# A change to a kernel

A Trainium2 kernel in Tile. Each change is traced through the code before it is run; then its result is given, and at the end why.

## The inputs

From the reference program:

~~~python
D_MODEL = 1024
BATCH = 1
SEQ = 256
DEPTH = 2
N_META = 16
HG_HEADS = 8
HG_DK = 128
HG_DV = D_MODEL // HG_HEADS
HG_DIM_K = HG_HEADS * HG_DK
HG_DIM_V = HG_HEADS * HG_DV
CHUNK = 16
PAD_FRONT = (-N_META) % CHUNK
CONV_DIM = D_MODEL
CONV_WIDTH = 31
D_FF = 2816
N_EXPERTS = 8
TOP_K = 2
D_FF_EXPERT = 3584
N_DENSE = (DEPTH + 1) // 2
N_MOE = DEPTH // 2
DN_ALPHA = (2 * DEPTH) ** 0.25
DN_BETA = (8 * DEPTH) ** -0.25
LN_EPS = 1e-5
RMS_EPS = 1e-6
OFF_Q = 0
OFF_F = OFF_Q + HG_DIM_K
OFF_I = OFF_F + HG_DIM_K
OFF_OG = OFF_I + HG_DIM_V
OFF_CV = OFF_OG + HG_DIM_V
OFF_CG = OFF_CV + CONV_DIM
OFF_GA = OFF_CG + CONV_DIM
OFF_GB = OFF_GA + D_MODEL
IN_COLS = OFF_GB + D_MODEL
kernel_name = "hgrn2_conformer_gated_moe_deepnorm"
~~~

The reference program's inputs, by name, type and shape:

~~~text
x: float32 [1, 256, 1024]
meta_tokens: float32 [16, 1024]
ln_in_g: float32 [1024]
ln_in_b: float32 [1024]
w_in: float32 [2, 1024, 8192]
lower_bounds: float32 [2, 1024]
hg_norm_g: float32 [2, 1024]
w_hg_out: float32 [2, 1024, 1024]
conv_w: float32 [2, 31, 1024]
conv_b: float32 [2, 1024]
conv_ln_g: float32 [2, 1024]
conv_ln_b: float32 [2, 1024]
w_conv_out: float32 [2, 1024, 1024]
w_out: float32 [2, 1024, 1024]
ln1_g: float32 [2, 1024]
ln1_b: float32 [2, 1024]
ffn_w_gate: float32 [1, 1024, 2816]
ffn_w_up: float32 [1, 1024, 2816]
ffn_w_down: float32 [1, 2816, 1024]
moe_router: float32 [1, 1024, 8]
moe_w_gate: float32 [1, 8, 1024, 3584]
moe_w_up: float32 [1, 8, 1024, 3584]
moe_w_down: float32 [1, 8, 3584, 1024]
ln2_g: float32 [2, 1024]
ln2_b: float32 [2, 1024]
~~~

## The kernel

This version passes the check below. Parts that the changes do not touch are left out, as marked.

~~~python
from contextlib import ExitStack
import concourse.bass as bass
import concourse.tile as tile
from concourse import mybir
from concourse.masks import make_identity
F32 = mybir.dt.float32
F32R = mybir.dt.float32r
I32 = mybir.dt.int32
U8 = mybir.dt.uint8
AF = mybir.ActivationFunctionType
ALU = mybir.AluOpType
AX = mybir.AxisListType
PSUM = bass.MemoryType.PSUM
P = 128
D = 1024
KB = D // P
NM = 16
S = 256
T = NM + S
NH = 8
TAPS = 31
PADL = TAPS - 1
FF = 2816
NE = 8
FFE = 3584
ALPHA = 4.0 ** 0.25
LN_EPS = 1e-5
# ... lines 28 to 33 stand in the diff
MID = 3
BP = (2, 3, 3, 4)
ORD = (0, 0), (0, 1), (1, 0)
FIRST = NE - 1
ORDER = [0, 2, 3, 4, 5, 6, 7]
WIDE = [0] * 21 + [1] * 21
G23, GSL, GW = (0, 4), (2, 3), (3, 1)
LATE = 3
CUT = 768
WARM = 22, 4, 11, 14, 13
VECS = ["lower_bounds", "hg_norm_g", "conv_b", "conv_ln_g", "conv_ln_b",
        "ln1_g", "ln1_b", "ln2_g", "ln2_b"]
def f32(ap):
    return ap.bitcast(F32)
class Halves:
    def __init__(self, tiles):
        self.t = tiles
    def blk(self, b, lo=0, hi=None):
        t = self.t[b // 4]
        return t[:, b % 4, lo:t.shape[2] if hi is None else hi]
# ... lines 54 to 65 left out
class Tables:
    LOG, SIG, SILU = "natural_log_exp_and_others", "sigmoid_and_others", "silu_and_others"
    SETS = {AF.Exp: (LOG,), AF.Ln: (LOG,), AF.Sigmoid: (SIG,), AF.Silu: (SILU,), AF.Tanh: (SILU, SIG)}
# ... lines 69 to 75 left out
    def activation(self, out, in_, func, **k):
        self.need(func)
        return self.eng.activation(out, in_, func, **k)
class Trunk:
    def __init__(self, ctx, tc, I, out):
        self.ctx, self.tc, self.nc, self.I, self.out = ctx, tc, tc.nc, I, out
# ... lines 82 to 85 left out
        self.hs = pool("halves", 17)
# ... lines 87 to 90 left out
        self.ps = pool("psum", 3, space=PSUM)
# ... lines 92 to 94 left out
        self.stream, self.fill, self.pend = [], [], []
        self.t_pe = self.t_dve = 0.0
        self.V = Priced(self.nc.vector, self)
        self.A = Tables(self.nc.scalar)
    def name(self, s="t"):
        self.n += 1
        return f"{s}{self.n}"
    def half(self, n, dt=F32, nm="hs", k=4):
        return self.hs.tile([P, k, n], dt, tag="hs", name=self.name(nm))
    def wide(self, n):
        return self.hs.tile([P, 4, n], F32, tag="wide", name=self.name("wide"), bufs=2)
    def halves(self, n, dt=F32, nm="hs"):
        return Halves([self.half(n, dt, nm), self.half(n, dt, nm)])
    def tmp(self, shape, dt=F32):
        return self.tp.tile(shape, dt, tag="tmp", name=self.name("tmp"))
    def mm(self, shape=(P, 512)):
        return self.ps.tile(list(shape), F32, tag="mm", name=self.name("mm"))
    def ca(self, shape=(P, 512)):
        return self.pc.tile(list(shape), F32, tag="ca", name=self.name("ca"))
    def st(self, shape=(P, 512)):
        return self.pst.tile(list(shape), F32, tag="st", name=self.name("st"))
    def warm(self, n):
        ps = self.ca((P, P))
        for _ in range(n):
# ... lines 119 to 121 left out
    def pump(self):
        for _ in range(1 if self.fill else 2):
            if self.stream:
                try:
                    next(self.stream[0])
                except StopIteration:
                    self.stream.pop(0)
        self.t_dve = max(self.t_dve, self.t_pe - 6.0)
        while self.fill and self.t_dve < self.t_pe - 2.0:
            try:
                next(self.fill[0])
            except StopIteration:
                self.fill.pop(0)
    def drain(self):
        while self.stream:
            try:
                next(self.stream[0])
            except StopIteration:
                self.stream.pop(0)
    def finish_fill(self):
        while self.fill:
            try:
                next(self.fill[0])
            except StopIteration:
                self.fill.pop(0)
    def flush(self):
        pend, self.pend = self.pend, []
        for f in pend:
            f()
    def split_half(self, hi, lo, src):
        self.A.activation(hi, src, AF.Copy, scale=0.5)
        self.V.scalar_tensor_tensor(lo, src, 0.5, f32(hi), op0=ALU.mult, op1=ALU.subtract)
    def split(self, hi, lo, src, eng=None):
        self.A.activation(hi, src, AF.Copy)
        (eng or self.V).tensor_tensor(lo, src, f32(hi), op=ALU.subtract)
    def plan(self):
        I = self.I
        u = []
        def piece(w, a, b, c0):
            u.append(w[a:b, c0:c0 + CW].rearrange("(k p) n -> p k n", p=P))
# ... lines 162 to 168 left out
        def layer(l):
            wi = I["w_in"][l]
            mat = {n: (wi, i * D) for i, n in enumerate(["Q", "F", "I", "OG", "CV", "CG", "GA", "GB"])}
            mat["CO"], mat["HO"], mat["WO"] = [(I[n][l], 0) for n in ("w_conv_out", "w_hg_out", "w_out")]
            at = lambda n, j: (mat[n][0], mat[n][1] + j * CW)
# ... lines 174 to 177 left out
            while order:
# ... lines 179 to 197 left out
    def load_ahead(self, upto):
        while len(self.loaded) < min(upto, len(self.units)):
            src = self.units[len(self.loaded)]
            src = src() if callable(src) else src
            if self.in_hs(len(self.loaded)):
                t = self.hs.tile([P, GR], F32, tag="hs", name=self.name("raw"))
# ... lines 204 to 220 left out
            hi = self.wp.tile([P, GR], F32R, tag="whi", name=self.name("whi"))
            lo = self.wp.tile([P, GR], F32R, tag="wlo", name=self.name("wlo"))
# ... lines 223 to 241 left out
    def take(self, n):
        i = self.used
        self.used += n
        self.prep(self.used)
        return [(hi[:, k, :], lo[:, k, :]) for hi, lo in self.ready[i:i + n] for k in range(hi.shape[1])]
    def gemm(self, x, lo, n, evac, psums=None, start=True, stop=True, kmap=None, kouter=False, before=None):
# ... lines 248 to 251 left out
        ps = psums or [self.mm((P, n)) for _ in range(2)]
        its = [(i, c) for i in range(k) for c in range(2)] if kouter else [(i, c) for c in range(2) for i in range(k)]
        for j, (i, c) in enumerate(its):
# ... lines 255 to 258 left out
            first, last = start and i == 0, stop and i == k - 1
# ... lines 260 to 271 left out
    def gemm_both(self, x, n, evacs, other, before=None):
        nc = self.nc
        ps = [[f((P, n)) for _ in range(2)] for f in (self.mm, other)]
        for i in range(KB):
# ... lines 276 to 280 left out
            for part, y in ORD:
                for u in range(2):
                    for c in range(2):
                        first, last = i == 0 and (part, y) == ORD[0], i == KB - 1 and (part, y) == ORD[2]
# ... lines 285 to 294 left out
    def consts(self):
        nc, cp, I = self.nc, self.cp, self.I
        self.ident = cp.tile([P, P], F32, name="ident")
# ... lines 298 to 306 left out
        nc.gpsimd.iota(a, pattern=[[1, P]], base=0, channel_multiplier=0)
        nc.gpsimd.iota(b, pattern=[[0, P]], base=0, channel_multiplier=1)
# ... lines 309 to 326 left out
    def params(self):
        nc, cp, I = self.nc, self.cp, self.I
        first = self.tmp([2 * KB, P])
        for i, nm in enumerate(("ln_in_g", "ln_in_b")):
            nc.scalar.dma_start(first[i * KB:(i + 1) * KB], I[nm].rearrange("(b p) -> b p", p=P))
        raw = self.hs.tile([P, 5, P], F32, tag="hs", name="params")
# ... lines 333 to 404 left out
        nc, I = self.nc, self.I
# ... lines 406 to 408 left out
            t = self.hs.tile([P, D], F32, tag="hs", name=self.name("xt"))
# ... lines 410 to 417 left out
        (last, _, k), (t0, _, _), (t1, _, _) = self.xt
# ... lines 419 to 425 left out
        self.A.activation(t0, t0, AF.Identity, scale=rs0, bias=nm)
# ... lines 427 to 430 left out
        pt = self.st()
# ... lines 432 to 451 left out
    def norm_sums(self, s, r, first, eng=None):
# ... lines 453 to 472 left out
        self.A.activation(v, v, AF.Ln, bias=self.eps[:, 0:1])
        self.A.activation(rs, v, AF.Exp, scale=-0.5)
# ... lines 475 to 481 left out
    def post_norm(self, r, s, g, b):
# ... lines 483 to 502 left out
        self.A.activation(v, v, AF.Ln, bias=self.eps[:, 0:1])
        self.A.activation(rs, v, AF.Exp, scale=-0.5)
        for i in range(1, ahead):
            shift(i)
        low = []
# ... lines 508 to 525 left out
        self.A.activation(r.blk(i), f32(h[0].blk(i)), AF.Copy, scale=ALPHA)
# ... lines 527 to 529 left out
        self.V.tensor_tensor(x, x, ps, op=ALU.add)
        if b < KB - 1:
            self.norm_sums(s, x, b == 0)
    def conv(self, l, u, ready, s, t0, n, out):
        nc = self.nc
        cw = self.cw[l]
        for j in range(4):
# ... lines 537 to 540 left out
            for tap in range(TAPS):
                for c in range(2):
                    b = 2 * j + c
                    src = u.blk(b, t0 + tap, t0 + tap + n)
# ... lines 545 to 555 left out
        for _ in range(2):
# ... lines 557 to 573 left out
    def forget(self, l, j, f, k):
        def evac(i, ps):
            ff, kk = f[:, (2 * j + i) % 4, :], k[:, (2 * j + i) % 4, :]
            self.A.activation(ff, ps, AF.Sigmoid)
            self.A.activation(kk, ps, AF.Sigmoid, scale=-1.0)
            if l:
                lb, om = self.lb[:, 2 * j + i:2 * j + i + 1], self.omlb[:, 2 * j + i:2 * j + i + 1]
                self.A.activation(ff, ff, AF.Identity, scale=om, bias=lb)
                self.A.activation(kk, kk, AF.Copy, scale=om)
        return evac
    def values(self, i, ps, j):
# ... lines 585 to 588 left out
        def turn():
            pt = self.ca()
            for b in range(2):
                nc.tensor.transpose(pt[:, b * P:(b + 1) * P], self.vals[i][:, b * P:(b + 1) * P], self.ident)
            self.A.activation(self.v[:, :, 2 * j + i, :], pt[:, :S].rearrange("p (b v) -> p b v", b=2), AF.Copy)
            if a == 3:
                self.pend.append(turn_tail)
# ... lines 596 to 600 left out
    def attention(self, hf, f, k, q):
# ... lines 602 to 604 left out
        banks = {}
# ... lines 606 to 609 left out
        def products(h, r=1):
            b = banks[h, r] = []
            p = self.ca()
            n = P - h if h >= 8 else P
            at = 0
            for w in (slice(0, P), slice(P, S)):
                d = p[:n, at:at + 2 * P].rearrange("p (a n) -> p a n", a=4)
                qw = runs(q, w, h, r)
                for i in range(4):
                    nc.tensor.matmul(d[:, i, :], k[:, i, w.start:w.start + n], qw[:, i], start=True, stop=True)
                at += 2 * P
                b.append(d)
                self.t_pe += 0.8
            if h <= 8:
                d = self.ca((P, 2 * NM))[:4 * NM]
                nc.tensor.matmul(d, kt.rearrange("p a t -> p (a t)"), runs(q, slice(S, T), h, r), start=True, stop=True)
                b.append(d.rearrange("p (a n) -> p a n", a=4))
                self.t_pe += 0.2
# ... lines 628 to 642 left out
        def join(h):
            def parts(x):
# ... lines 645 to 649 left out
            last = lambda x: x[:, :, h - 1:h] if h <= 8 else x[:, :, :, h - 1:h]
            (fl, fr), (kl, _), (_, qr) = parts(f), parts(k), parts(q)
            fl, fr = last(fl), last(fr)
# ... lines 653 to 675 left out
        hs = (1, 2, 4, 8, 16, 32, 64)
        even, odd = [lambda x, r=r: x.rearrange("p a (m r) -> p a m r", r=2)[:, :, :, r] for r in range(2)]
        def times(x, y):
            V.tensor_tensor(x, x, y, op=ALU.mult)
# ... lines 680 to 730 left out
    def mixer(self, l, h, before=None, residual=None):
# ... lines 732 to 742 left out
        sg = {}
# ... lines 744 to 827 left out
    def ffn(self, h):
# ... lines 829 to 832 left out
        hid = Halves(gh), Halves(gl)
# ... lines 834 to 867 left out
    def spread_rows(self, *names):
# ... lines 869 to 874 left out
        def part(r, dst):
# ... lines 876 to 881 left out
    def router_weights(self):
# ... lines 883 to 887 left out
        part = cp.tile([P, 2, NE], F32, name="rwp")
# ... lines 889 to 898 left out
        res += [self.hs.tile([P, D], F32, tag="wide", name=self.name("res"), bufs=2) for _ in range(2)]
# ... lines 900 to 908 left out
    def out_proj1(self, mx, res):
        nc = self.nc
        st = self.cp.tile([P, 2, 4, 6], F32, name="st1")
        lt = [self.st((P, NE)) for _ in range(2)]
        self.logit = self.cp.tile([P, 2, NE], F32, name="logit")
        def logits(j):
            pt = self.ca((P, 2, 2, P))
            for i in range(2):
                for tt in range(2):
                    k = 2 * j + i
                    nc.tensor.transpose(pt[:, i, tt, :], res[tt][:, k * P:(k + 1) * P], self.ident)
            t = self.tmp([P, 2, S])
            self.A.activation(t, pt.rearrange("p i t n -> p i (t n)"), AF.Copy)
            def f():
                for i in range(2):
                    k = 2 * j + i
                    for tt in range(2):
                        nc.tensor.matmul(lt[tt], t[:, i, tt * P:(tt + 1) * P], self.rw[:, 0, k, :], start=k == 0, stop=k == KB - 1)
            return f
        late = []
        for j in range(4):
            w = self.take(2)
            ps = [self.mm((P, CW)) for _ in range(2)]
            def products(k, tt):
                a = mx[0].blk(k, tt * P, (tt + 1) * P), mx[1].blk(k, tt * P, (tt + 1) * P)
                nc.tensor.matmul(ps[tt], a[0], w[k][0], start=k == 0, stop=False)
                nc.tensor.matmul(ps[tt], a[0], w[k][1], start=False, stop=False)
                nc.tensor.matmul(ps[tt], a[1], w[k][0], start=False, stop=k == KB - 1)
            if j == 0:
                for k in range(KB):
                    for tt in range(2):
                        products(k, tt)
            for tt in range(2):
                for k in range(KB if j else 0):
                    products(k, tt)
                v = res[tt][:, j * CW:(j + 1) * CW]
                nc.vector.tensor_tensor(v, ps[tt], v, op=ALU.add)
                nc.vector.bn_stats(st[:, tt, j, :], v)
                if tt == 0:
                    self.flush()
                    self.prep(self.used + SPLIT - 2)
                    if j:
                        late.append(logits(j - 1))
                elif late:
                    late.pop()()
# ... lines 954 to 957 left out
        for tt in range(2):
            nc.vector.bn_aggr(mv[:, tt], st[:, tt].rearrange("p c s -> p (c s)"))
        self.A.activation(rs, mv[:, :, 1], AF.Ln, bias=self.eps[:, 0:1])
        self.A.activation(rs, rs, AF.Exp, scale=-0.5)
# ... lines 962 to 965 left out
        w, z = slice(0, CUT), slice(CUT, D)
        def centre(tt, c):
            v.scalar_tensor_tensor(res[tt][:, c], res[tt][:, c], mv[:, tt, 0:1], g[:, c], op0=ALU.subtract, op1=ALU.mult)
        def scale(tt, c):
            v.scalar_tensor_tensor(res[tt][:, c], res[tt][:, c], rs[:, tt:tt + 1], b[:, c], op0=ALU.mult, op1=ALU.add)
# ... lines 971 to 973 left out
        centre(1, slice(0, D))
# ... lines 975 to 977 left out
        nc.gpsimd.tensor_tensor(res[0][:, w], res[0][:, w], b[:, w], op=ALU.add)
        for tt in range(2):
            lg = self.logit[:, tt]
            v.scalar_tensor_tensor(lg, lt[tt], rs[:, tt:tt + 1], self.rsum[:, 1], op0=ALU.mult, op1=ALU.add)
            v.scalar_tensor_tensor(lg, self.rsum[:, 0], nm[:, tt:tt + 1], lg, op0=ALU.mult, op1=ALU.add)
        self.affine = [lambda: scale(1, slice(0, D)), lambda: (centre(0, z), scale(0, z))]
        return res
    def moe_consts(self):
        nc, cp, I = self.nc, self.cp, self.I
        self.iota = cp.tile([P, 2 * P], F32, name="iota")
        nc.gpsimd.iota(self.iota, pattern=[[1, 2 * P]], base=0, channel_multiplier=0, allow_small_or_imprecise_dtypes=True)
        self.fold = cp.tile([P, SLIM], F32, name="fold")
        for i in range(2):
            nc.vector.tensor_copy(self.fold[i * SLIM:(i + 1) * SLIM], self.ident[i * SLIM:(i + 1) * SLIM, i * SLIM:(i + 1) * SLIM])
        self.count_all, self.count_before = [cp.tile([P, P], F32R, name=nm) for nm in ("count_all", "count_before")]
        t = self.tmp([P, P])
# ... lines 994 to 1002 left out
        self.rt = cp.tile([P, KB, NE], F32, name="rt")
        nc.gpsimd.dma_start(self.rt, I["moe_router"][0].rearrange("(k p) e -> p k e", p=P))
    def rank(self, out, x):
        v = self.nc.vector
        n = x.shape[1]
        sh = [P, n, NE, NE]
        gt, eq = self.tmp(sh), self.tmp(sh)
        xj, xe = x[:, :, None, :].to_broadcast(sh), x[:, :, :, None].to_broadcast(sh)
        v.tensor_tensor(eq, xj, xe, op=ALU.is_equal)
        v.tensor_tensor(gt, xj, xe, op=ALU.is_gt)
        v.tensor_tensor(eq, eq, self.tie[:, None].to_broadcast(sh), op=ALU.mult)
        v.tensor_tensor(gt, gt, eq, op=ALU.add)
        v.tensor_reduce(out, gt, axis=AX.X, op=ALU.add)
    def route(self):
        nc, cp = self.nc, self.cp
        v = nc.vector
        small = lambda nm, sh, dt=F32: cp.tile(sh, dt, name=nm)
# ... lines 1020 to 1022 left out
        nt, pp = self.st((P, 1, NE)), self.ca((P, 2, NE))
# ... lines 1024 to 1030 left out
        key, self.key = small("key", [P, 2, NE]), small("keyp", [P, 2, NE])
        v.scalar_tensor_tensor(key, pp, 1.0, f32(sel), op0=ALU.add, op1=ALU.mult)
        v.tensor_scalar(key, key, -1.0, None, op0=ALU.add)
        cnt = small("cnt", [P, 1, NE])
        at = small("at", [P, NE, NE])
        def sorted_by_count(out, x):
            n = x.shape[1]
            t = self.tmp([P, n, NE, NE])
            v.tensor_tensor(t, at[:, None].to_broadcast([P, n, NE, NE]), x[:, :, None, :].to_broadcast([P, n, NE, NE]),
                            op=ALU.mult)
            v.tensor_reduce(out, t, axis=AX.X, op=ALU.add)
        by, er = small("by", [P, 1, NE]), small("er", [P, 1, NE])
        ei, n = small("ei", [P, 2, NE]), small("ein", [P, 2, NE], I32)
        self.index, self.expert, self.count = n[:, 0], {}, n[:, 1]
        def ranks():
            v.tensor_copy(cnt, nt)
            v.tensor_copy(by, cnt)
            v.memset(by[:, :, FIRST:FIRST + 1], 2.0 * S)
            self.rank(er, by)
        def experts():
            v.tensor_tensor(at, er.to_broadcast([P, NE, NE]), self.iota[:, :NE, None].to_broadcast([P, NE, NE]), op=ALU.is_equal)
            sorted_by_count(ei[:, 0:1], self.iota[:, None, :NE])
            sorted_by_count(ei[:, 1:2], cnt)
            v.tensor_copy(n, ei)
        order = [ranks, experts, lambda: sorted_by_count(self.key, key), lambda: self.overflow(ei[:, 1])]
        exps, rest = self.gates(lg, f32(sel), sorted_by_count)
        self.exps, self.late = exps, [*order, rest]
# ... lines 1058 to 1069 stand in the diff
        mx, ex, sm = small("mx", [P, 2]), small("ex", [P, 2, NE]), small("sm", [P, 2])
        self.gate = small("gatep", [P, 2, NE])
        def exps():
            v.tensor_reduce(mx, lg, axis=AX.X, op=ALU.max)
            v.tensor_tensor(ex, lg, mx[:, :, None].to_broadcast([P, 2, NE]), op=ALU.subtract)
            self.A.activation(ex, ex, AF.Exp)
            self.A.need(AF.Silu)
        def rest():
            v.tensor_tensor(ex, ex, sel, op=ALU.mult)
            v.tensor_reduce(sm, ex, axis=AX.X, op=ALU.add)
            v.reciprocal(sm, sm)
            v.tensor_tensor(ex, ex, sm[:, :, None].to_broadcast([P, 2, NE]), op=ALU.mult)
            sorted_by_count(self.gate, ex)
# ... lines 1083 to 1090 left out
    def moe_units(self, seq):
        I = self.I
        def piece(kind, p, g, h):
            e = self.expert_of(p)
            e = bass.ds(e, 1) if p else slice(e, e + 1)
            if kind == "d":
                r = (4 * g + h) * P
                src = I["moe_w_down"][0, e, r:r + P, :]
            else:
                src = I["moe_w_gate" if kind == "g" else "moe_w_up"][0, e, 2 * h * P:(2 * h + 2) * P, g * 512:(g + 1) * 512]
            return src.rearrange("e (k p) n -> p (e k) n", p=P)
        return [lambda a=(kind, p, g, h): piece(*a) for kind, p, g in seq for h in range(4)]
    @staticmethod
    def moe_seq(positions, wide=(), last=None):
        extra = [(kind, 1, g) for g in range(G) for kind in "gud"]
        wide = list(wide)
        seq = []
        for p in positions:
            for g in range(G):
                seq += [("g", p, g), ("u", p, g)]
                if g and (p != last or g < G - LATE):
                    seq.append(("d", p, g - 1))
                for _ in range(wide.pop(0) if wide else 0):
                    seq.append(extra.pop(0))
            seq += [("d", p, g) for g in range(G - 1 if p != last else G - LATE - 1, G)]
        return seq
# ... lines 1117 to 1126 stand in the diff
        n = len(ps)
        per = D // (n * P)
        xs, box = {}, {"left": KB}
        def slice_(k):
            def f():
                if k % per == 0:
                    xs[k // per] = self.hs.tile([P, per, n, P], F32R, tag="hs", name=self.name("xg"))
                oh = box["oh"]
                pt = self.ca((P, n, 2, SLIM))
                for part in range(2):
                    for tt in range(2):
                        nc.tensor.matmul(pt[:, :, part, :], self.parts[part][tt][:, k * P:(k + 1) * P],
                                         oh[:, tt], start=tt == 0, stop=tt == 1)
                dst = xs[k // per][:, k % per].rearrange("p n (a s) -> p n a s", a=2)
                def evac():
                    box["left"] -= 1
                    if k % 2:
                        self.A.activation(dst, pt, AF.Copy)
                    else:
                        nc.vector.tensor_copy(dst, pt)
                self.pend.append(evac)
                if now:
                    self.flush()
            return f
        for i, p in enumerate(ps):
            self.x[p] = [lambda k, i=i: xs[k // per][:, k % per, i, :], box, i]
        todo = [lambda: box.update(oh=self.one_hot(ps, key, SLIM))] + [slice_(k) for k in range(KB)]
# ... lines 1154 to 1156 left out
        else:
            self.tasks += todo
    def gather(self, ps, key, width, now=False, first=None):
        nc = self.nc
        n = len(ps) * width
        per = D // width
        xs, box = {}, {"left": KB}
        def tiles():
            box["oh"] = self.one_hot(ps, key, width)
            for p in ps:
                for part in range(2):
                    for j in range(KB // per):
                        xs[p, part, j] = self.hs.tile([P, per, width], F32R, tag="hs", name=self.name("xg"))
            if first:
                first()
        def slice_(kk, part):
            def f():
                src, oh = self.parts[part], box["oh"]
                pt = self.ca((P, 2, len(ps), width))
                for i in range(2):
                    k = 2 * kk + i
                    for tt in range(2):
                        nc.tensor.matmul(pt[:, i], src[tt][:, k * P:(k + 1) * P], oh[:, tt], start=tt == 0, stop=tt == 1)
                def evac():
                    box["left"] -= 1
                    for i, p in enumerate(ps):
                        dst = xs[p, part, 2 * kk // per][:, 2 * kk % per:2 * kk % per + 2, :]
                        if part:
                            self.A.activation(dst, pt[:, :, i], AF.Copy)
                        else:
                            nc.vector.tensor_copy(dst, pt[:, :, i])
                self.pend.append(evac)
                if now:
                    self.flush()
            return f
        for i, p in enumerate(ps):
            self.x[p] = [[lambda k, part=part, p=p: xs[p, part, k // per][:, k % per, :] for part in range(2)], box, i]
        todo = [tiles] + [slice_(kk, part) for part in range(2) for kk in range(4)]
        if now:
            for f in todo:
# ... lines 1197 to 1268 stand in the diff
        for s, y in zip(self.sum, ys):
            for c in range(2):
                w = s[:, c * 512:(c + 1) * 512]
                if g == 0:
                    self.A.activation(w, y[c], AF.Copy)
                else:
                    self.nc.vector.tensor_tensor(w, w, y[c], op=ALU.add)
# ... lines 1276 to 1316 stand in the diff
            return
        s = self.sg[p]
        def turn():
            pt = self.ca((P, 2, 4, SLIM))
            for j, x in enumerate((s, t)):
                for i in range(4):
# ... lines 1323 to 1329 stand in the diff
                self.hid[p, g] = fs
            self.pend.append(act)
        self.pend2.append(turn)
    def turned(self, oh, i, m, keep=False):
        x = f32(oh[:, :, i])
        box = []
        if oh.shape[3] == SLIM:
            t = self.tmp([P, 2, 2, SLIM])
            self.nc.vector.tensor_copy(t, x[:, :, None, :].to_broadcast([P, 2, 2, SLIM]))
            x = t.rearrange("p t a s -> p t (a s)")
        def turn():
            box.append(self.four(F32R)[:, :m * 2 * P].rearrange("p (m t s) -> p m t s", m=m, t=2) if keep else
                       self.tmp([P, m, 2, P], F32R))
            pt = self.ca((P, m, 2, P))
            for j in range(m):
                for tt in range(2):
                    self.nc.tensor.transpose(pt[:, j, tt, :], x[:, tt, j * P:(j + 1) * P], self.ident)
            self.pend.append(lambda: self.A.activation(box[0], pt, AF.Copy))
        return box, turn
    def turn_ahead(self, p):
        _, box, i = self.x[p]
        self.ot[p], turn = self.turned(box["oh"], i, 1, True)
        self.tasks.append(turn)
    def finish(self, p):
        nc = self.nc
        ys = self.y.pop(p)
        _, box, i = self.x[p]
        oh = box["oh"]
        width = oh.shape[3]
        parts = []
        for y in ys:
            yh, yl = [self.hs.tile([P, D], F32R, tag="hs", name=self.name("ys")) if self.y_hs or len(ys) == 2 else self.four(F32R)
                      for _ in range(2)]
            for c in range(2):
                w = slice(c * 512, (c + 1) * 512)
                self.split(yh[:, w], yl[:, w], y[c])
            parts.append((yh, yl))
        m = len(ys)
        if p in self.ot:
            ot, todo = self.ot.pop(p), []
        else:
            ot, turn = self.turned(oh, i, m)
            todo = [turn]
        def back(tt, c):
            def f():
                w = slice(c * 512, (c + 1) * 512)
                z = self.ca((P, 512))
                k = 0
                for j in range(m):
                    for part in parts[j]:
                        nc.tensor.matmul(z, ot[0][:, j, tt, :], part[:, w], start=k == 0, stop=k == 2 * m - 1)
                        k += 1
                a = self.acc[tt][:, w]
                self.pend.append(lambda: nc.vector.scalar_tensor_tensor(a, z, self.gate[:, tt, p:p + 1], a,
                                                                        op0=ALU.mult, op1=ALU.add))
            return f
        work = todo + [back(tt, c) for tt in range(2) for c in range(2)]
        self.tasks = self.tasks + work if p == 1 else work + self.tasks
    def second(self):
        late, self.pend2 = self.pend2, []
        for f in late:
            f()
    def moe_run(self, seq, start, ahead=0, wide=(), slim=()):
        for n, (kind, p, g) in enumerate(seq):
            if kind == "g" and (p, g) in start:
                start[p, g]()
            while self.x[p][1]["left"]:
                if self.pend:
                    self.flush()
                else:
                    self.tasks.pop(0)()
            self.moe_item(kind, p, g, p in wide, p in slim)
            self.second()
            for i in range(4 if n < ahead else 1):
                if self.tasks:
                    if i:
                        self.flush()
                    self.tasks.pop(0)()
                    if n < ahead:
                        self.flush()
        while self.pend or self.pend2 or self.tasks:
            self.flush()
            self.second()
            if self.tasks:
                self.tasks.pop(0)()
    def moe(self, ht):
        nc = self.nc
        self.x, self.y, self.hid, self.sg, self.tasks, self.pend2, self.acc = {}, {}, {}, {}, [], [], ht
        late = []
        self.prep(self.used + SPLIT, late)
        key = self.route()
        slim = range(4, NE)
        seq = self.moe_seq(ORDER, WIDE, ORDER[-1])
        hh, hl = [[self.hs.tile([P, D], F32R, tag="hs", name=self.name("hp")) for _ in range(2)] for _ in range(2)]
        self.A.activation(hh[1], ht[1], AF.Copy)
        w, z = slice(0, CUT), slice(CUT, D)
        def rest():
            self.A.activation(hh[0][:, w], ht[0][:, w], AF.Copy)
            self.affine[1]()
            self.A.activation(hh[0][:, z], ht[0][:, z], AF.Copy)
            low = lambda eng, tt, c: eng.tensor_tensor(hl[tt][:, c], ht[tt][:, c], f32(hh[tt][:, c]), op=ALU.subtract)
            low(nc.vector, 1, slice(0, D))
            low(nc.gpsimd, 0, w)
            low(nc.vector, 0, z)
            self.exps()
            for f in late:
                f()
        self.parts = hh, hl
        self.gather([0], key, CAP, True, rest)
        self.tasks += [lambda tt=tt: self.A.activation(ht[tt], ht[tt], AF.Copy, scale=ALPHA) for tt in range(2)]
        self.ot, self.y_hs = {}, False
        self.units += self.moe_units(seq[21:])
# ... lines 1442 to 1448 stand in the diff
        self.last_stats(ht)
    def moe_rest(self, ht):
        nc = self.nc
        self.sum, self.sg, self.x, self.y = None, {}, {}, {}
# ... lines 1453 to 1459 stand in the diff
                        self.y_hs = p > 2
                        n = nc.values_load(self.count[0:1, p:p + 1], min_val=0, max_val=S)
# ... lines 1462 to 1468 stand in the diff
                            self.gather_slim([p], key2, now=True)
                            self.moe_run(seq, {}, slim=[p])
            self.A.need(AF.Ln)
            self.last_stats(ht)
        with self.tc.manual_schedule():
            self.last_norm(ht)
    def last_stats(self, r):
        for tt in range(2):
            for c in range(2):
                self.nc.vector.bn_stats(self.stats[:, tt, c], r[tt][:, c * 512:(c + 1) * 512])
    def last_norm(self, r):
        nc, V = self.nc, self.nc.vector
        mv, rs, nm = self.moments
        g, b = self.gb["ln2_g"], self.gb["ln2_b"]
        for tt in range(2):
            V.bn_aggr(mv[:, tt], self.stats[:, tt, 0:2].rearrange("p c s -> p (c s)"))
        self.A.activation(rs, mv[:, :, 1], AF.Ln, bias=self.eps[:, 0:1])
        self.A.activation(rs, rs, AF.Exp, scale=-0.5)
        w, z = slice(0, CUT), slice(CUT, D)
        for tt in range(2):
# ... lines 1489 to 1494 left out
            nc.gpsimd.tensor_tensor(r[tt][:, z], r[tt][:, z], b[:, z], op=ALU.add)
            V.scalar_tensor_tensor(r[tt][:, w], r[tt][:, w], rs[:, tt:tt + 1], b[:, w], op0=ALU.mult, op1=ALU.add)
            nc.sync.dma_start(out[:, w], r[tt][:, w])
            nc.sync.dma_start(out[:, z], r[tt][:, z])
    def setup(self):
        for _ in range(3):
# ... lines 1501 to 1506 left out
        for _ in range(4):
            yield
        total()
    def run(self):
# ... lines 1511 to 1519 left out
        with self.tc.manual_schedule():
# ... lines 1521 to 1533 left out
            def before(i):
                if i + 2 <= KB:
                    block(i + 2)
            self.stream.append(self.setup())
# ... lines 1538 to 1544 left out
        self.mp = self.ctx.enter_context(self.tc.tile_pool(name="moe", bufs=2))
# ... lines 1546 to 1556 left out
def kernel(**inputs):
# ... lines 1558 to 1562 left out
    for name in _INS:
        a = np.ascontiguousarray(inputs[name])
        arrays[f"in_{name}_dram"] = a
        aps[name] = nc.dram_tensor(f"in_{name}_dram", a.shape, mybir.dt.from_np(a.dtype), kind="ExternalInput").ap()
    out = nc.dram_tensor("out_0_dram", (1, S, D), F32, kind="ExternalOutput").ap()
# ... lines 1568 to 1571 left out
~~~

## The check

Each version is built for the chip and then run in the instruction-level simulator with its race detector on. The run must end, and the outputs must be finite and agree with the reference within bounds. A version can fail by a data race, a semaphore race, a deadlock, NaN or inf, wrong values, a read of memory that it has not written, or a refusal by the build. The simulator fills memory that was never written with NaN and refuses most reads of bytes that still belong to an earlier tile. Tile gives a tile its slot at its first write; tiles of one tag take their slots in the order in which the code first writes them, while other ready work may be reordered; a deadlock over slots is found when the kernel is built.

## Change 1, to the kernel above

~~~diff
--- before.py
+++ after.py
@@ -28,6 +28,7 @@
 RMS_EPS = 1e-6
 G = FFE // 512
 CW, CAP, SLIM, GR = 256, 128, 64, 1024
+FULL, SECOND = CAP + SLIM, "second"
 RAW, SPLIT, DENSE = 6, 6, 244
 AHEAD, EXTRA, END = DENSE + 6, 6, 340
 PIECES = DENSE + 8 * 12 * G
@@ -1058,12 +1059,12 @@
         return key[:, :, FIRST:FIRST + 1]
     def overflow(self, count):
         v = self.nc.vector
-        t = self.tmp([P, 3])
+        t = self.tmp([P, 4])
         self.over = self.cp.tile([P, 1], I32, name="over")
-        for j, (p, cap) in enumerate(((0, CAP), (2, CAP), (4, SLIM))):
+        for j, (p, cap) in enumerate(((0, CAP), (1, FULL), (2, CAP), (4, SLIM))):
             v.tensor_scalar(t[:, j:j + 1], count[:, p:p + 1], -float(cap), 0.0, op0=ALU.add, op1=ALU.max)
-        v.tensor_tensor(t[:, 0:1], t[:, 0:1], t[:, 1:2], op=ALU.add)
-        v.tensor_tensor(self.over, t[:, 0:1], t[:, 2:3], op=ALU.add)
+        v.tensor_tensor(t[:, 0:2], t[:, 0:2], t[:, 2:4], op=ALU.add)
+        v.tensor_tensor(self.over, t[:, 0:1], t[:, 1:2], op=ALU.add)
     def gates(self, lg, sel, sorted_by_count):
         nc, v = self.nc, self.nc.vector
         small = lambda nm, sh: self.cp.tile(sh, F32, name=nm)
@@ -1117,10 +1118,12 @@
     def one_hot(self, ps, key, width):
         n = len(ps)
         oh = self.mp.tile([P, 2, n, width], F32R, tag="oh", name=self.name("oh"), bufs=3)
-        sh = [P, n, width]
+        parts = [(0, FULL, 0), (FULL, width, CAP)] if width > CAP else [(0, width, 0)]
         for tt in range(2):
-            self.nc.vector.tensor_tensor(oh[:, tt], self.iota[:, None, :width].to_broadcast(sh),
-                                         key[:, tt, ps[0]:ps[-1] + 1, None].to_broadcast(sh), op=ALU.is_equal)
+            for a, b, c in parts:
+                sh = [P, n, b - a]
+                self.nc.vector.tensor_tensor(oh[:, tt, :, a:b], self.iota[:, None, c:c + b - a].to_broadcast(sh),
+                                             key[:, tt, ps[0]:ps[-1] + 1, None].to_broadcast(sh), op=ALU.is_equal)
         return oh
     def gather_slim(self, ps, key, now=False):
         nc = self.nc
@@ -1197,72 +1200,94 @@
                 f()
         else:
             self.tasks += todo
+    def gather_lanes(self, p, key):
+        nc = self.nc
+        xs, box = {}, {"left": KB}
+        def tiles():
+            box["oh"] = self.one_hot([p], key, 2 * CAP)
+            for part in (0, 1, SECOND):
+                xs[part] = self.hs.tile([P, KB, P], F32R, tag="hs", name=self.name("xg"))
+        def slice_(kk, part):
+            def f():
+                src, oh = self.parts[part], box["oh"]
+                pt = self.ca((P, 2, 2 * CAP))
+                for i in range(2):
+                    k = 2 * kk + i
+                    for tt in range(2):
+                        nc.tensor.matmul(pt[:, i], src[tt][:, k * P:(k + 1) * P], oh[:, tt, 0], start=tt == 0, stop=tt == 1)
+                def evac():
+                    box["left"] -= 1
+                    b = slice(2 * kk, 2 * kk + 2)
+                    a = slice(part * SLIM, (part + 1) * SLIM)
+                    for dst, v in ((xs[part][:, b], pt[:, :, :CAP]), (xs[SECOND][:, b, a], pt[:, :, CAP:FULL])):
+                        if part:
+                            self.A.activation(dst, v, AF.Copy)
+                        else:
+                            nc.vector.tensor_copy(dst, v)
+                self.pend.append(evac)
+            return f
+        self.x[p] = [[lambda k, part=part: xs[part][:, k, :] for part in range(2)], box, 0]
+        self.x[SECOND] = [lambda k: xs[SECOND][:, k, :], box, 0]
+        self.tasks += [tiles] + [slice_(kk, part) for part in range(2) for kk in range(4)]
     def moe_item(self, kind, p, g, wide, slim):
         nc = self.nc
+        lanes = [(p, False), (SECOND, True)] if wide else [(p, slim)]
         if kind == "d" and wide:
             self.y[p] = [[self.ca((P, 512)) for _ in range(2)], [self.mm((P, 512)) for _ in range(2)]]
         elif kind == "d" and g == 0:
             self.y[p] = [[self.st((P, 512)) for _ in range(2)]]
-        while kind == "d" and (p, g) not in self.hid:
+        while kind == "d" and any((q, g) not in self.hid for q, _ in lanes):
             self.flush()
             self.second()
         if kind != "d":
-            x = self.x[p][0]
-            banks = [self.mm((P, 512)) for _ in range(2 if wide else 1)]
-        if kind == "d":
-            f = self.hid.pop((p, g))
+            banks = [self.mm((P, 512)) for _ in lanes]
+        else:
+            hid = [self.hid.pop((q, g)) for q, _ in lanes]
         near = kind == "d" and p != NE - 1 and g == G - 2 and not wide
         for h in range(4):
-            w = self.take(1)
+            (whi, wlo), *more = self.take(1)
             if kind == "d":
-                whi, wlo = w[0]
-                for j, y in enumerate(self.y[p]):
-                    for c in range(2):
-                        cc = slice(c * 512, (c + 1) * 512)
-                        if slim:
-                            nc.tensor.matmul(y[c], f[:, h], whi[:, cc], start=h + g == 0, stop=False)
-                            nc.tensor.matmul(y[c], f[:, h], wlo[:, cc], start=False, stop=h == 3 and g == G - 1)
-                            continue
-                        a, b = [x[:, h, j * P:(j + 1) * P] for x in f]
-                        first, last = h == 0 and (wide or g == 0), h == 3 and (wide or g == G - 1)
-                        nc.tensor.matmul(y[c], a, whi[:, cc], start=first, stop=False)
-                        nc.tensor.matmul(y[c], a, wlo[:, cc], start=False, stop=False)
-                        nc.tensor.matmul(y[c], b, whi[:, cc], start=False, stop=last)
+                first, last = h == 0 and (wide or g == 0), h == 3 and (wide or g == G - 1)
+                for c in range(2):
+                    cc = slice(c * 512, (c + 1) * 512)
+                    high, low = [], []
+                    for (_, thin), y, f in zip(lanes, self.y[p], hid):
+                        high += [(y[c], f[:, h])] if thin else [(y[c], f[0][:, h]), (y[c], f[1][:, h])]
+                        low += [(y[c], f[:, h] if thin else f[0][:, h])]
+                    self.products(high, low, whi[:, cc], wlo[:, cc], first, last)
             else:
-                for j in range(4 if wide else 1):
-                    for i, (whi, wlo) in enumerate(w):
-                        first, last = h == 0 and i == 0, h == 3 and i == 1
-                        if slim:
-                            nc.tensor.matmul(banks[0], x(2 * h + i), whi, start=first, stop=False)
-                            nc.tensor.matmul(banks[0], x(2 * h + i), wlo, start=False, stop=last)
-                            continue
-                        a, b = x[0](2 * h + i), x[1](2 * h + i)
-                        if wide:
-                            dst = banks[j // 2][:, (j % 2) * CW:(j % 2 + 1) * CW]
-                            cc = slice(j * P, (j + 1) * P)
-                            first = first and j % 2 == 0
-                            nc.tensor.matmul(dst, whi[:, cc], a, start=first, stop=False, skip_group_check=True)
-                            nc.tensor.matmul(dst, whi[:, cc], b, start=False, stop=False, skip_group_check=True)
-                            nc.tensor.matmul(dst, wlo[:, cc], a, start=False, stop=last, skip_group_check=True)
-                        else:
-                            nc.tensor.matmul(banks[0], a, whi, start=first, stop=False)
-                            nc.tensor.matmul(banks[0], b, whi, start=False, stop=False)
-                            nc.tensor.matmul(banks[0], a, wlo, start=False, stop=last)
+                for i, (whi, wlo) in enumerate([(whi, wlo), *more]):
+                    high, low = [], []
+                    for (q, thin), d in zip(lanes, banks):
+                        x, k = self.x[q][0], 2 * h + i
+                        high += [(d, x(k))] if thin else [(d, x[0](k)), (d, x[1](k))]
+                        low += [(d, x(k) if thin else x[0](k))]
+                    self.products(high, low, whi, wlo, h == 0 and i == 0, h == 3 and i == 1)
             if h in ((0, 2) if near else (1,)):
                 self.flush()
             if near and h == 1:
                 self.second()
             self.prep(self.used + SPLIT - 1)
-        if slim and kind != "d":
-            self.pend.append(lambda: self.fold_parts(kind, p, g, banks[0]))
-        elif kind == "g":
-            self.pend.append(lambda: self.silu(p, g, banks))
-        elif kind == "u":
-            self.pend.append(lambda: self.times(p, g, banks, wide))
-        elif wide:
-            self.pend.append(lambda: self.gain(p, g, self.y[p]))
-        elif g == G - 1:
-            self.pend.append(lambda: self.finish(p))
+        if kind == "d":
+            if wide:
+                self.pend.append(lambda: self.gain(p, g, self.y[p]))
+            elif g == G - 1:
+                self.pend.append(lambda: self.finish(p))
+            return
+        for (q, thin), d in zip(lanes, banks):
+            if thin:
+                self.pend.append(lambda q=q, d=d: self.fold_parts(kind, q, g, d))
+            elif kind == "g":
+                self.pend.append(lambda q=q, d=d: self.silu(q, g, d))
+            else:
+                self.pend.append(lambda q=q, d=d: self.times(q, g, d))
+    def products(self, high, low, whi, wlo, first, last):
+        seen = []
+        for d, x in high:
+            self.nc.tensor.matmul(d, x, whi, start=first and not any(d is e for e in seen), stop=False)
+            seen.append(d)
+        for d, x in low:
+            self.nc.tensor.matmul(d, x, wlo, start=False, stop=last)
     def gain(self, p, g, ys):
         if g == 0:
             self.sum = [self.four(F32) for _ in ys]
@@ -1276,41 +1301,34 @@
         if g == G - 1:
             self.y[p] = [[s[:, c * 512:(c + 1) * 512] for c in range(2)] for s in self.sum]
             self.finish(p)
-    def silu(self, p, g, banks):
-        t = self.four(F32) if len(banks) == 2 else self.tmp([P, 512])
-        for i, b in enumerate(banks):
-            self.A.activation(t[:, i * 512:(i + 1) * 512], b, AF.Silu)
+    def silu(self, p, g, bank):
+        t = self.lane_tmp(p)
+        self.A.activation(t, bank, AF.Silu)
         self.sg[p] = t
+    def lane_tmp(self, p):
+        if p == 1:
+            self.shared = self.four(F32)
+        return self.tmp([P, 512]) if p not in (1, SECOND) else self.shared[:, :512] if p == 1 else self.shared[:, 512:]
     def four(self, dt):
         return self.mp.tile([P, D], dt, tag="four", name=self.name("four"), bufs=6)
-    def times(self, p, g, banks, wide):
-        nc = self.nc
-        if wide:
-            f = self.four(F32)
-            for i, b in enumerate(banks):
-                nc.vector.tensor_tensor(f[:, i * 512:(i + 1) * 512], self.sg[p][:, i * 512:(i + 1) * 512], b, op=ALU.mult)
-            fh, fl = [self.hs.tile([P, 4, CW], F32R, tag="hs", name=self.name("fw")) for _ in range(2)]
+    def times(self, p, g, bank):
+        nc = self.nc
+        f = self.lane_tmp(p)
+        nc.vector.tensor_tensor(f, self.sg[p], bank, op=ALU.mult)
+        fs = self.hs.tile([P, 2, 4, P], F32R, tag="hs", name=self.name("fs"))
+        fh, fl = fs[:, 0], fs[:, 1]
+        def turn():
+            pt = self.ca((P, 4, P))
+            for i in range(4):
+                nc.tensor.transpose(pt[:, i, :], f[:, i * P:(i + 1) * P], self.ident)
             def split():
-                self.split(fh, fl, f.rearrange("p (b n) -> p b n", b=4))
+                self.split(fh, fl, pt)
                 self.hid[p, g] = fh, fl
-            self.pend2.append(split)
-        else:
-            f = self.tmp([P, 512])
-            nc.vector.tensor_tensor(f, self.sg[p], banks[0], op=ALU.mult)
-            fs = self.hs.tile([P, 2, 4, P], F32R, tag="hs", name=self.name("fs"))
-            fh, fl = fs[:, 0], fs[:, 1]
-            def turn():
-                pt = self.ca((P, 4, P))
-                for i in range(4):
-                    nc.tensor.transpose(pt[:, i, :], f[:, i * P:(i + 1) * P], self.ident)
-                def split():
-                    self.split(fh, fl, pt)
-                    self.hid[p, g] = fh, fl
-                self.pend.append(split)
-            self.pend2.append(turn)
+            self.pend.append(split)
+        self.pend2.append(turn)
     def fold_parts(self, kind, p, g, bank):
         nc = self.nc
-        t = self.tmp([P, 512])
+        t = self.lane_tmp(p)
         self.A.activation(t, bank, AF.Copy)
         if kind == "g":
             self.sg[p] = t
@@ -1323,7 +1341,7 @@
                     nc.tensor.matmul(pt[:, j, i, :], x[:, i * P:(i + 1) * P], self.fold, start=True, stop=True)
             def act():
                 a, f = self.tmp([P, 4, SLIM]), self.tmp([P, 4, SLIM])
-                fs = self.tmp([P, 4, P], F32R)
+                fs = self.hs.tile([P, 4, P], F32R, tag="hs", name=self.name("fs")) if p == SECOND else self.tmp([P, 4, P], F32R)
                 self.A.activation(a, pt[:, 0], AF.Silu)
                 nc.vector.tensor_tensor(f, a, pt[:, 1], op=ALU.mult)
                 self.split(fs[:, :, :SLIM], fs[:, :, SLIM:], f)
@@ -1442,7 +1460,7 @@
         self.tasks += self.late
         self.moe_run(seq, {G23: lambda: self.gather([2, 3], self.key, CAP),
                            GSL: lambda: self.gather_slim(slim, self.key),
-                           GW: lambda: self.gather([1], self.key, 2 * CAP),
+                           GW: lambda: self.gather_lanes(1, self.key),
                            (7, 1): lambda: self.spread_rows("ln2_g", "ln2_b"),
                            (7, 4): lambda: self.turn_ahead(7)}, 2, [1], slim)
         self.A.need(AF.Ln)
@@ -1453,7 +1471,7 @@
         over = nc.values_load(self.over[0:1, 0:1], min_val=0, max_val=S)
         with self.tc.If(over > 0):
             key2 = self.cp.tile([P, 2, NE], F32, name="key2")
-            for ps, cap in (((0,), CAP), ((2, 3), CAP), ((4, 5, 6, 7), SLIM)):
+            for ps, cap in (((0,), CAP), ((1,), FULL), ((2, 3), CAP), ((4, 5, 6, 7), SLIM)):
                 nc.vector.tensor_scalar(key2, self.key, -float(cap), None, op0=ALU.add)
                 with ExitStack() as inner:
                     for p in ps:
@@ -1462,7 +1480,7 @@
                         inner.enter_context(self.tc.If(n > cap))
                         seq = self.moe_seq([p])
                         self.units += self.moe_units(seq)
-                        if cap == CAP:
+                        if cap >= CAP:
                             self.gather([p], key2, CAP, now=True)
                             self.moe_run(seq, {})
                         else:
~~~

### Trace

1. Hunks in order.
- Constants `FULL` = 192, `SECOND`.
- `overflow`: tmp [P,4], adds position 1 with cap 192.
- `one_hot`: width 256 is written in two column ranges of tag `oh`.
- `gather_lanes`: three `hs` tiles [P,8,128] F32R, `ca` tiles (P,2,256).
- `moe_item`: lanes, `banks` from `mm`, `y` from `ca`/`mm`/`st`, new `products` with new start/stop placement.
- `silu`, `lane_tmp`, `times`: shared `four` tile, `times` always transposes through `ca`, `fs` in `hs`.
- `fold_parts`: `lane_tmp`; `fs` in `hs` for SECOND.
- `moe`: GW calls `gather_lanes`.
- `moe_rest`: a branch for position 1, `cap >= CAP`.

2. `overflow`. Columns 0..3 are each written by `tensor_scalar`; `t[:, 0:2] + t[:, 2:4]`, then column 0 + column 1. All four terms reach `over`.

3. `one_hot` at width 256: parts (0,192,0) and (192,256,128). Columns 0..191 match slots 0..191; columns 192..255 match iota 128..191 again, inside `iota`'s 256 columns. Widths 128 and 64 are not `> CAP` and keep one part. All of `oh` is written.

4. `gather_lanes`. `pt` is 2×256 fp32 = 2 KiB, one bank. For i=0 the matmuls run start, stop on columns 0..255, then i=1 on 256..511; the second start clears bits only, and group 0 is already closed. kk=0..3 gives b = 0:2 … 6:8; part 0 fills `xs[0]` and `xs[SECOND][:, :, 0:64]`, part 1 fills `xs[1]` and 64:128. Eight evacs against `left` = 8. Each evac has one PSUM input on VectorE or ScalarE. Layout hi|lo agrees with `gather_slim`'s `"p n (a s) -> p n a s", a=2`. `moe_run` loops on `self.x[1][1]["left"]`, the same box SECOND uses.

5. Does the scatter match? `turned` with `oh.shape[3]` = 256 transposes j=0 (slots 0..127) and j=1 (columns 128..255 = slots 128..191 twice). The thin `y` has rows 0..63 from `fs[:, :, :SLIM]` (hi) and 64..127 from the lo half; the doubled one-hot adds both into the token. `back` runs 2·m = 4 matmuls, start at k=0, stop at k=3. Consistent.

6. Start flags, g/u wide. `high` = [(d0,x0),(d0,x1),(d1,x)]. At h=0,i=0: start True, False (`d is e`), True. d0 and d1 are separate `mm` tiles, so separate banks. `low` = [(d0,x0),(d1,x)], both `stop=last`, each the final matmul of its bank at h=3,i=1. Shapes: lhsT [128,128], rhs 512 columns, since a g piece is 2 k-rows × 512 and `take(1)` gives two pairs. Non-wide thick: a·whi, b·whi, a·wlo as before.

7. Start flags, d. `y[c]` is the same list element in both `high` entries, so identity holds. Wide: four banks, 2 `ca` + 2 `mm`, each started at h=0, stopped at h=3. Non-wide: start at h=0,g=0, stop at h=3,g=6, equal to the removed `h + g == 0` form. A d piece has k=1, so `more` is empty. `zip(lanes, self.y[p], hid)` pairs lane 1 (thick, tuple `fh, fl`, `f[0][:, h]` = [128,128]) with `ca`, SECOND (`f[:, h]`) with `mm`.

8. `lane_tmp` order. For g: pend holds silu(1), then fold_parts(SECOND): tile A made, halves 0:512 and 512:1024 written. For u: times(1) makes tile B, reads `self.sg[1]` (A low), writes B low; fold_parts writes B high and takes `s = self.sg[SECOND]` (A high). No other call with p==1 falls between the two pend entries. Both halves are written before their reads, and Tile orders these.

9. `four` slots, bufs 6. The sequence: G=7, extras begin at (4,0) after 21 zeros, one per group, 21 over positions 4,5,6. `sum` takes 2 from g=0 of position 1. A lives from the g extra until `turn`, B from the u extra until both turns. Old code held `t` (silu) until `times`, and `f` over the same span as B. `finish` of slim positions takes 2: 2+2+2 = 6 at most. A now lives until SECOND's turn instead of `times`; `pend2` runs at `self.second()` right after the item that flushed, a few lines later. finish(4) is flushed in ("g",5,0) after d(4,6); extras issued by then: 7, namely g,u,d,g,u,d,g(1,2), so sum 2 + A 1 + 2 = 5. finish(5): 14 extras, the last u(1,4), flushed within d(5,6) at h=1, turns at the following `second()`, traced before finish(5). Count 2+A+B+2 = 6, and the `back` tasks of finish(4) were traced long before. It fits.

10. `mm` slots, 3. Trip (4,1): g, u, d(4,0), extra u(1,0). u(4,1)'s pend is flushed at h=1 of d(4,0), so the wide item finds its two banks. Next g(4,2) takes the third and flushes the wide evacs at h=1. At group (4,0) the extra g(1,0) directly follows u(4,0): u's bank is unevacuated, plus two = 3. Both wide banks are now first written at h=0; g(4,0)'s bank was released by the flush inside u(4,0). Exactly 3, no cycle.

11. `ca` slots. The `pc` pool size is left out. After the flush of a wide u, `second()` now runs two turns, two `ca` tiles whose evacs sit in pend, then one task may take another. Run it: extra u(1,0) ends (4,1); in g(4,2) h=1 flush; `second()` makes 2 tiles; u(4,2) flushes them at h=1. The pend2 of slim u(4,1) ran after d(4,0), evacuated in u(1,0). A task tile would be a third; the old wide d held 2 `ca` plus pending ones. With `back` tasks present at (5,0..) and u(1,2) being extra 8 at (5,0): g(5,1) is followed by two turns and a task, three tiles; at (5,0) no d precedes, so u(5,0)'s fold is flushed in u(1,2), evacuated in g(5,1). Peak three. PSUM has 8 banks, `mm` 3; the split of the other 5 between `ca` and `st` is not printed.

12. Wide d: `y` tiles get slots at first write, after the `hid` loop; `hid[1,g]` and `hid[SECOND,g]` were set one group earlier. `gain` evacuates at h=1 of the next item.

13. `hs` slots, 17. Gather: old per = 4, two j × two parts = 4 tiles; new 3. Hidden: old `fh, fl` 2 tiles; new two `fs`, 4 KiB and 2 KiB, within the 4 KiB xg size. The count falls by one. The `tmp` pool gains `a`, `f` for SECOND, short-lived; its size is left out.

14. `moe_rest`, position 1. `key2` = key − 192, gather width 128, covering up to 64 remaining tokens; unselected keys go negative and match nothing. `lane_tmp(1)` uses `shared[:, :512]` only, two `four` tiles, plus finish's 2 (`y_hs` false): inside 6. `finish` m=1, width 128. The nested `If` closes per tuple through `ExitStack`. `over` > 0 whenever count[1] > 192.

15. Weighing. No printed line shows a fault. The remaining exposure is a slot deadlock on `ca` or `tmp`, whose sizes are unprinted. The riskiest new access is the thin lane's scatter through columns 128..255 of `oh`, closed by `(FULL, width, CAP)` in `one_hot`. The version is expected to pass.

Verdict before the run: it passes the check (chance of passing: 72 in 100).

### Result

The version deadlocked.

~~~text
DeadlockException: Deadlock detected!
Tile four4385_21223 (needed by I-20043, BassTileConditionalBlock from kernel.py::1472) is waiting for a slot of tag 'four' of pool 'moe' (bufs=6); only 2 of that tag's slots are held (by four3794_19069, four3795_19071), but this control-flow block can't start until as many are free as its body uses.
If the tiles on a line above must be live at the same time, raise bufs= for their tag or give some of them another tag.
  line 1586, in kernel: with tile.TileContext(nc) as tc:
~~~

## Trying a fix

The conditional block at line 1472 is `with self.tc.If(over > 0)` in `moe_rest`. It waits for tag `four`: four3794 and four3795 hold two of six slots, so its body needs more than four. The holders are likely the `ln2_g` and `ln2_b` rows from `spread_rows`, which `last_norm` reads after the block. Formerly only `finish` of positions 0 and 2 made `four` tiles there, two each. The new tuple `((1,), FULL)` lets `lane_tmp(1)` make fourteen more over seven groups, half of each unused because no SECOND lane exists; `finish(1)` adds two, since `p > 2` is false. Step 14 set these against six. A repair can return the body to its old demand: `tmp` without SECOND, as other plain positions use, and `hs` for `finish(1)`, as position 3 uses.

~~~diff
--- before.py
+++ after.py
@@ -1307,7 +1307,9 @@
         self.sg[p] = t
     def lane_tmp(self, p):
+        if SECOND not in self.x or p not in (1, SECOND):
+            return self.tmp([P, 512])
         if p == 1:
             self.shared = self.four(F32)
-        return self.tmp([P, 512]) if p not in (1, SECOND) else self.shared[:, :512] if p == 1 else self.shared[:, 512:]
+        return self.shared[:, :512] if p == 1 else self.shared[:, 512:]
     def four(self, dt):
         return self.mp.tile([P, D], dt, tag="four", name=self.name("four"), bufs=6)
@@ -1476,5 +1478,5 @@
                 with ExitStack() as inner:
                     for p in ps:
-                        self.y_hs = p > 2
+                        self.y_hs = p == 1 or p > 2
                         n = nc.values_load(self.count[0:1, p:p + 1], min_val=0, max_val=S)
                         inner.enter_context(self.tc.If(n > cap))
~~~

`moe_rest` empties `self.x` and never adds SECOND, so position 1 takes `tmp` there, while the main run keeps the shared tile. The block's `four` tiles are again only those of `finish(0)` and `finish(2)`, four in all beside the two held. Position 1 now loads `hs` and `tmp` as position 3 does, which fitted before. A later fault in the doubled lanes may still have been hidden, but the build had passed through their trace, so passing is likelier. Chance of passing: 77 in 100.

The patched version passed the check.

The run confirms that the two hunks together cure the build fault; the patched version was not run on a chip. Neither hunk was tested alone, and that the ln2 rows hold the two slots remains a guess at left-out lines. Both lanes keep the shared tile in the main run, so no part of the change is given up; `finish(1)` inside the block now draws on `hs`.

## Why change 1 failed

A conditional block cannot start until as many slots of a tag are free as its body uses; the message states this rule. The kernel was protected by `self.y_hs = p > 2`, which left `four` to positions 0 and 2 inside the block. How Tile counts a body's use is not printed. It is not the plain total: `times` makes 28 `hs` tiles there against 17 slots, and the patched version passes.

On a chip. The build stops while the instructions are being ordered, so no program exists and nothing reaches a chip.

The trace in hindsight. Step 14 went wrong: "two `four` tiles, plus finish's 2 (`y_hs` false): inside 6". It assumed that all six slots were free on entry, and that only the live peak of position 1 counted. The tiles of positions 0 and 2 stand in the same outer `If` and were never added.

The printed `self.y_hs = p > 2` was the sign. It diverts positions 3 to 7 from `four` to `hs` only inside this block. Position 1 falls on the `four` side of that test, and the trace did not ask why the limit stood there.

Step 15 is false in "No printed line shows a fault" and in placing the remaining exposure on `ca` or `tmp`. Step 9 covered only the main run and left out the kept tile of `turn_ahead(7)`. Step 12 dates `hid` one trip too early: for d(1,0), at the end of trip (4,2), the splits that set it run in u(4,2), in the same trip, which is harmless. Step 11 is one short in "Peak three": after d(1,4), in trip (6,0), the two `ca` banks of `y`, the turn of u(6,0) and one `back` task of `finish(5)` make four in the order of the code, before the next flush; this is harmless too, since the patched version passes with the same sequence. The trace named no second fault.

To carry over. When a change adds a branch or new allocations inside a `tc.If`, count for each tag every tile the whole body makes, across sibling and nested branches, and compare that with `bufs` minus the slots held across the block. A total within that number fits; a larger total is a warning to look closer, not yet a proof of a deadlock. Check whether helpers shared with the main path take that tag there too.
